# One shared four-slot tile tag for Strassen results, MLP evacuation tiles and hidden-activation loads, with restaged operand preparation

A Trainium2 kernel in Tile, reviewed for correctness before it was run.

## The reference

~~~python
import jax, jax.numpy as jnp
from jax import lax
import numpy as np
D_MODEL = 2048
BATCH = 1
SEQ = 512
DEPTH = 1
HEAD_DIM = 64
A_HEADS = 8
A_WIDTH = A_HEADS * HEAD_DIM
CHUNK = 128
B_WIDTH = 768
CONV_WIDTH = 3
DILATION_PATTERNS = ((128, 1), (512, 4), (2048, 16))
C_HEADS_PER_PATTERN = 4
C_HEADS = C_HEADS_PER_PATTERN * len(DILATION_PATTERNS)
C_WIDTH = C_HEADS * HEAD_DIM
D_MIX = A_WIDTH + B_WIDTH + C_WIDTH
PROJ_SIZES = (A_WIDTH, A_WIDTH, B_WIDTH, B_WIDTH, B_WIDTH, C_WIDTH, C_WIDTH, C_WIDTH)
PROJ_SPLITS = tuple(int(s) for s in np.cumsum(PROJ_SIZES)[:-1])
D_IN_PROJ = sum(PROJ_SIZES)
D_FF = 4 * D_MODEL
EPS = 1e-6
kernel_name = 'hymba_style_sgu_shortconv_dilated_attn'
def rms_norm(x, g):
    x32 = x.astype(jnp.float32)
    y = x32 * lax.rsqrt(jnp.mean(x32 * x32, axis=-1, keepdims=True) + EPS)
    return (y * g.astype(jnp.float32)).astype(x.dtype)
def spatial_gating(u, v, w_s, b_s):
    bsz, s = u.shape[:2]
    n_chunks = s // CHUNK
    vc = v.reshape(bsz, n_chunks, CHUNK, A_HEADS, HEAD_DIM)
    w_causal = jnp.tril(w_s)
    mixed = jnp.einsum('hij,bcjhd->bcihd', w_causal, vc) + b_s.T[None, None, :, :, None]
    return u * mixed.reshape(bsz, s, A_WIDTH)
def short_gated_conv(b_gate, c_gate, xb, w_conv):
    z = c_gate * xb
    zp = jnp.pad(z, ((0, 0), (CONV_WIDTH - 1, 0), (0, 0)))
    s = z.shape[1]
    conv = sum(w_conv[i] * zp[:, i:i + s] for i in range(CONV_WIDTH))
    return b_gate * conv
def head_rms_norm(x, g):
    x32 = x.astype(jnp.float32)
    return x32 * lax.rsqrt(jnp.mean(x32 * x32, axis=-1, keepdims=True) + EPS) * g.astype(jnp.float32)
def dilated_window_attention(q, k, v, window, dilation):
    bsz, s, h, d = q.shape
    length = s // dilation
    blk = window // dilation
    nb = -(-length // blk)
    lp = nb * blk
    def to_sub(t):
        t = t.reshape(bsz, length, dilation, h, d).transpose(0, 2, 1, 3, 4)
        t = jnp.pad(t, ((0, 0), (0, 0), (0, lp - length), (0, 0), (0, 0)))
        return t.reshape(bsz, dilation, nb, blk, h, d)
    qb = to_sub(q)
    kb = to_sub(k)
    vb = to_sub(v.astype(jnp.float32))
    pad_prev = ((0, 0), (0, 0), (1, 0), (0, 0), (0, 0), (0, 0))
    kcat = jnp.concatenate([jnp.pad(kb, pad_prev)[:, :, :-1], kb], axis=3)
    vcat = jnp.concatenate([jnp.pad(vb, pad_prev)[:, :, :-1], vb], axis=3)
    scores = jnp.einsum('brnqhd,brnkhd->brnhqk', qb, kcat) * (HEAD_DIM ** -0.5)
    qi = jnp.arange(blk)[:, None]
    kj = jnp.arange(2 * blk)[None, :]
    band = (kj >= qi) & (kj <= qi + blk)
    has_prev = jnp.arange(nb)[:, None, None] > 0
    mask = band[None] & (has_prev | (kj >= blk)[None])
    scores = jnp.where(mask[None, None, :, None], scores, -jnp.inf)
    m = jnp.max(scores, axis=-1, keepdims=True)
    e = jnp.exp(scores - m)
    den = jnp.sum(e, axis=-1, keepdims=True)
    o = jnp.einsum('brnhqk,brnkhd->brnhqd', e, vcat) / den
    lse = (m + jnp.log(den))[..., 0]
    o = o.transpose(0, 1, 2, 4, 3, 5).reshape(bsz, dilation, lp, h, d)[:, :, :length]
    o = o.transpose(0, 2, 1, 3, 4).reshape(bsz, s, h, d)
    lse = lse.transpose(0, 1, 2, 4, 3).reshape(bsz, dilation, lp, h)[:, :, :length]
    lse = lse.transpose(0, 2, 1, 3).reshape(bsz, s, h)
    return o, lse
def dilated_mixture(q, k, v, q_g, k_g):
    bsz, s = q.shape[:2]
    q = head_rms_norm(q.reshape(bsz, s, C_HEADS, HEAD_DIM), q_g)
    k = head_rms_norm(k.reshape(bsz, s, C_HEADS, HEAD_DIM), k_g)
    v = v.reshape(bsz, s, C_HEADS, HEAD_DIM)
    outs, lses = [], []
    for g, (window, dilation) in enumerate(DILATION_PATTERNS):
        sl = slice(g * C_HEADS_PER_PATTERN, (g + 1) * C_HEADS_PER_PATTERN)
        o, lse = dilated_window_attention(q[:, :, sl], k[:, :, sl], v[:, :, sl], window, dilation)
        outs.append(o)
        lses.append(lse)
    alpha = jax.nn.softmax(jnp.stack(lses, axis=0), axis=0)
    y = jnp.stack(outs, axis=0) * alpha[..., None]
    return y.transpose(1, 2, 0, 3, 4).reshape(bsz, s, C_WIDTH).astype(v.dtype)
def setup_inputs(seed: int = 0) -> dict:
    key = jax.random.key(seed)
    ks = jax.random.split(key, 12)
    n = jax.random.normal
    f32 = jnp.float32
    return {
        'x': n(ks[0], (BATCH, SEQ, D_MODEL), f32),
        'attn_norm': 1.0 + 0.02 * n(ks[1], (DEPTH, D_MODEL), f32),
        'w_in': n(ks[2], (DEPTH, D_MODEL, D_IN_PROJ), f32) * D_MODEL ** -0.5,
        'sgu_w': n(ks[3], (DEPTH, A_HEADS, CHUNK, CHUNK), f32) * CHUNK ** -0.5,
        'sgu_b': 1.0 + 0.1 * n(ks[4], (DEPTH, A_HEADS, CHUNK), f32),
        'conv_w': n(ks[5], (DEPTH, CONV_WIDTH, B_WIDTH), f32) * CONV_WIDTH ** -0.5,
        'q_norm': 1.0 + 0.02 * n(ks[6], (DEPTH, HEAD_DIM), f32),
        'k_norm': 1.0 + 0.02 * n(ks[7], (DEPTH, HEAD_DIM), f32),
        'w_out': n(ks[8], (DEPTH, D_MIX, D_MODEL), f32) * D_MIX ** -0.5,
        'mlp_norm': 1.0 + 0.02 * n(ks[9], (DEPTH, D_MODEL), f32),
        'w_mlp_in': n(ks[10], (DEPTH, D_MODEL, D_FF), f32) * D_MODEL ** -0.5,
        'w_mlp_out': n(ks[11], (DEPTH, D_FF, D_MODEL), f32) * D_FF ** -0.5,
    }
def reference(x, attn_norm, w_in, sgu_w, sgu_b, conv_w, q_norm, k_norm, w_out,
              mlp_norm, w_mlp_in, w_mlp_out):
    for l in range(DEPTH):
        h = rms_norm(x, attn_norm[l])
        p = h @ w_in[l]
        a_u, a_v, b_b, b_c, b_x, q, k, v = jnp.split(p, PROJ_SPLITS, axis=-1)
        y_a = spatial_gating(a_u, a_v, sgu_w[l], sgu_b[l])
        y_b = short_gated_conv(b_b, b_c, b_x, conv_w[l])
        y_c = dilated_mixture(q, k, v, q_norm[l], k_norm[l])
        x = x + jnp.concatenate([y_a, y_b, y_c], axis=-1) @ w_out[l]
        h = rms_norm(x, mlp_norm[l])
        x = x + jnp.square(jax.nn.relu(h @ w_mlp_in[l])) @ w_mlp_out[l]
    return x
_drawn_inputs = setup_inputs
def setup_inputs(seed=0):
    import zlib
    import numpy as np
    out = dict(_drawn_inputs(seed))
    spreads = {}
    factors = {'q_norm': 8.0, 'k_norm': 8.0, 'mlp_norm': 3.545}
    for name, (base, spread) in spreads.items():
        noise = np.random.default_rng([zlib.crc32(name.encode()), seed]).standard_normal(out[name].shape)
        drawn = base * np.exp(spread * noise) if base else spread * noise
        out[name] = __import__('jax').numpy.asarray(drawn.astype(out[name].dtype))
    for name, factor in factors.items():
        out[name] = (out[name] * factor).astype(out[name].dtype)
    return out
~~~

## The kernel before

This version passed the check below.

Parts that the change does not touch are left out, as marked.

~~~python
from collections import deque
from contextlib import ExitStack
import concourse.bass as bass
import concourse.tile as tile
from concourse import mybir
from concourse._compat import with_exitstack
from concourse.masks import make_identity
F32 = mybir.dt.float32
F32R = mybir.dt.float32r
AF = mybir.ActivationFunctionType
ALU = mybir.AluOpType
AX = mybir.AxisListType
P = 128
T = 512
TB = T // P
D = 2048
KT = D // P
DFF = 4 * D
HD = 64
EPS = 1e-6
OFF_U, OFF_VA, OFF_B, OFF_C, OFF_X, OFF_Q, OFF_K, OFF_V = 0, 512, 1024, 1792, 2560, 3328, 4096, 4864
NEG = -1e38
CHUNK_FF = 2048
KC = CHUNK_FF // P
AHEAD = 2
WARM = 8
NPAR = 60
# ... lines 28 to 43 left out
):
# ... lines 45 to 52 left out
    dram = ctx.enter_context(tc.tile_pool(name="dram", bufs=1, space=bass.MemoryType.DRAM))
    wdram = dram.tile([12, T], F32, name="wdram")
    def pool(name, bufs=1, side=None, **kw):
        return tc.tile_pool(name=name, bufs=bufs, side=side, **kw)
    cpool = ctx.enter_context(pool("consts"))
    xpool = ctx.enter_context(pool("xs"))
    wpool = ctx.enter_context(pool("wst", bufs=3))
    psm = ctx.enter_context(tc.tile_pool(name="psm", bufs=6, space=bass.MemoryType.PSUM))
    psx = ctx.enter_context(tc.tile_pool(name="psx", bufs=2, space=bass.MemoryType.PSUM))
    def main_ps(name):
        return psm.tile([P, T], F32, tag="main", name=name)
    def misc_ps(name):
        return psx.tile([P, T], F32, tag="misc", name=name)
    cnt = [0]
    def uid():
        cnt[0] += 1
        return cnt[0]
    tasks = deque()
    ordered = [False]
    def ordr(ins):
        return tc.keep_in_program_order(ins) if ordered[0] else ins
    def step():
        if tasks:
# ... lines 76 to 81 left out
    par = cpool.tile([P, NPAR], F32, name="par")
# ... lines 83 to 88 left out
    ones = cpool.tile([P, P], F32, name="ones")
    nc.gpsimd.memset(ones, 1.0)
    ident = cpool.tile([P, P], F32, name="ident")
    make_identity(nc, ident)
    scr = cpool.tile([P, 1], F32, name="scr")
# ... lines 94 to 97 left out
    xhl = xpool.tile([P, 2, KT, T], F32R, name="xhl")
    xh, xl = xhl[:, 0], xhl[:, 1]
    x1v = xhl.rearrange("p s k t -> p (s k t)").rearrange("p (k h s t) -> p k h s t", k=KT, h=2, s=2)
    rstd = cpool.tile([P, TB], F32, name="rstd")
    rstd4 = cpool.tile([P, TB], F32, name="rstd4")
    rbc = cpool.tile([P, T], F32, name="rbc")
    def load_w(src, n, first=False):
        i = uid()
        raw = wpool.tile([P, 2, T], F32, tag="raw", name=f"wr{i}")[:, :, :n]
        h = wpool.tile([P, 2, T], F32R, tag="wh", name=f"wh{i}")[:, :, :n]
        l = wpool.tile([P, 2, T], F32R, tag="wl", name=f"wl{i}")[:, :, :n]
# ... lines 109 to 117 left out
        if len(src.shape) == 4:
            for j in range(src.shape[2]):
                w = src.shape[3]
                nc.sync.dma_start(out=raw[:, :, j * w:(j + 1) * w], in_=src[:, :, j])
        else:
            nc.sync.dma_start(out=raw, in_=src)
        split(h, l, raw)
# ... lines 125 to 131 left out
    def behind(ins):
        tc.add_manual_dep(
# ... lines 134 to 139 left out
    def nat_group(src, n, stat, close, before_load=None):
        st = []
        def open_():
            i = uid()
            st.extend(main_ps(f"pn{i}_{t}")[:, :n] for t in range(TB))
        def mm(k, h, l):
            for t in range(TB):
                mm3(st[t], stat(k, t), (h, l), k == 0, k == KT - 1)
        return Group(pieces_of(src, n, list(range(KT))), mm, open_, lambda: close(st), before_load)
    def tr_group(src, nt, mov, close, order=None, before=None, tail=False):
        st = []
        order = list(range(KT)) if order is None else order
        parts = [(j, slice(0, T)) for j in range(nt)]
        if tail:
            parts[-1:] = [(nt - 1, slice(0, T // 2)), (nt - 1, slice(T // 2, T))]
        def open_():
            i = uid()
            st.extend(main_ps(f"pt{i}_{j}") for j in range(len(parts)))
            if before is not None:
                before()
# ... lines 160 to 169 left out
        if tail:
            g.parts, g.finish = parts, lambda n: close(st[n][:, parts[n][1]], *parts[n])
        return g
    def stream(groups):
        items = [(g, kp) for g in groups for kp in range(len(g.pieces))]
        loaded = {}
        def load(i):
            if i < len(items):
                g, kp = items[i]
                first = g.before_load(kp) if g.before_load is not None else None
                loaded[i] = g.load(kp) if isinstance(g, Strassen) else load_w(*g.pieces[kp], first)
        tail = groups[-1]
        for i in range(AHEAD):
            load(i)
        for i, (g, kp) in enumerate(items):
# ... lines 185 to 199 left out
            if kp == len(g.pieces) - 1:
                g.close()
        rest = [(len(tail.pieces) - 2 + n, loaded[len(items) - 2 + n]) for n in range(2)]
        for n in range(len(tail.parts)):
            for kp, (h, l) in rest:
                for k in range(2):
                    tail.mm(2 * kp + k, h[:, k], l[:, k], n)
            tail.finish(n)
    def split(dst_h, dst_l, src):
        ordr(nc.scalar.copy(out=dst_h, in_=src))
# ... lines 210 to 215 left out
    def rsqrt(dst, v, s, y):
# ... lines 217 to 219 left out
        nc.vector.scalar_tensor_tensor(out=s, in0=s, scalar=-0.5, in1=v, op0=ALU.mult, op1=ALU.mult)
        nc.vector.scalar_tensor_tensor(out=dst, in0=s, scalar=1.5, in1=y, op0=ALU.add, op1=ALU.mult)
    ms = cpool.tile([P, TB], F32, name="ms")
    tok = cpool.tile([P, TB, 2], F32, name="tok")
    DH = D // 2
    def x_tokens(i):
        t, half = divmod(i, 2)
        xn_t = p0.tile([P, DH], F32, tag="xn", name=f"xn{i}", bufs=3)
# ... lines 228 to 230 left out
    def stat_columns():
        nc.vector.tensor_tensor(out=ms, in0=tok[:, :, 0], in1=tok[:, :, 1], op=ALU.add)
        nc.vector.tensor_scalar(out=ms, in0=ms, scalar1=1.0 / D, scalar2=EPS, op0=ALU.mult, op1=ALU.add)
        rsqrt(rstd, ms, *[cpool.tile([P, TB], F32, name=f"rs_{n}") for n in "sy"])
        nc.vector.tensor_scalar(out=ms, in0=ms, scalar1=EPS, scalar2=None, op0=ALU.mult)
    def rstd_rows(spool):
        d = spool.tile([P, T], F32, name="drow")
# ... lines 238 to 243 left out
    def stat_x1():
        ssum = mlp["ssum"]
        ps = misc_ps(f"str{uid()}")
        nc.tensor.matmul(ps, lhsT=ones, rhs=ssum, start=True, stop=True)
        nc.vector.tensor_scalar(out=ssum, in0=ps, scalar1=1.0 / D, scalar2=EPS, op0=ALU.mult, op1=ALU.add)
        rsqrt(rbc, ssum, *[mlp["x1"].tile([P, T], F32, tag="sq", name=f"rsb_{n}", bufs=2) for n in "sy"])
    def stat_columns4(spool):
        d = spool.tile([P, TB, P], F32, name="d4")
        nc.vector.tensor_tensor(
            out=d, in0=rbc.rearrange("q (p b) -> q b p", b=4),
            in1=ident.unsqueeze(1).broadcast_to([P, TB, P]), op=ALU.mult,
        )
        nc.vector.tensor_reduce(out=rstd4, in_=d, axis=AX.X, op=ALU.add)
    def scaled_evac(dst, ps, t, scale):
        if t % 2:
            nc.vector.tensor_scalar(out=dst, in0=ps, scalar1=scale, scalar2=None, op0=ALU.mult)
        else:
            nc.scalar.activation(out=dst, in_=ps, func=AF.Copy, scale=scale)
    o_cm = pool("oraw", side="right")
    o_pool = o_cm.__enter__()
    oT = o_pool.tile([P, 6, T], F32, name="oT")
    md1 = o_pool.tile([P, TB, 2, 4], F32, name="md1")
    m23 = o_pool.tile([P, TB, 8], F32, name="m23")
    d23 = o_pool.tile([P, TB, 8], F32, name="d23")
# ... lines 268 to 275 left out
    def open_att():
# ... lines 277 to 280 left out
        qkT = att.tile([P, 2, 6, T], F32, name="qkT")
        v1 = [att.tile([P, TB, 4 * HD], F32R, name=f"v1{n}") for n in "hl"]
        v23 = [att.tile([P, TB, 8 * HD], F32R, name=f"v23{n}") for n in "hl"]
        mask1 = att.tile([P, 2 * P], F32, name="mask1")
        mask3 = att.tile([P, P], F32, name="mask3")
        wt = att.tile([P, 8, P], F32, name="wt")
# ... lines 287 to 289 left out
    def constants():
# ... lines 291 to 299 left out
        ind = att.tile([4, P], F32, name="ind")
# ... lines 301 to 306 left out
        nc.tensor.matmul(ps[:, :P], lhsT=ind, rhs=ind, start=True, stop=True)
        nc.vector.tensor_scalar(out=mask3, in0=ps[:, :P], scalar1=-NEG, scalar2=NEG, op0=ALU.mult, op1=ALU.add)
        nc.vector.tensor_tensor(out=mask3, in0=mask3, in1=causal, op=ALU.add)
        nc.sync.dma_start(out=wt, in_=sgu_wt)
        nc.gpsimd.affine_select(
            out=wt, in_=wt, compare_op=ALU.is_ge, fill=0.0, base=0, pattern=[[0, 8], [1, P]], channel_multiplier=-1,
        )
    def x_chunk(kp):
        xr = p0.tile([P, 2, T], F32, tag="xr", name=f"xr{kp}", bufs=2)
# ... lines 316 to 322 left out
    def x_statistics():
        squares = []
        def one(i):
            if i < 2 * TB:
                squares.append(x_tokens(i))
            if i >= 2:
                squares[i - 2]()
        for i in range(2 * TB + 2):
            tasks.extend([lambda i=i: one(i), None])
        tasks.append(stat_columns)
    def xstat(k, t):
        s = slice(t * P, (t + 1) * P)
# ... lines 335 to 337 left out
    def evac_qk(pss, which, half):
        ordered[0] = False
        gain = q_gain if which == 0 else k_gain
        if (which, half) == (0, 0):
            right["qk_pool"] = pool("qk", side="right")
            right["qk"] = right["qk_pool"].__enter__()
        qp = right["qk"]
        qn = qp.tile([P, TB, 384], F32, tag="qn", name=f"qn{which}{half}")
        ss = qp.tile([P, TB, 6], F32, tag="ss", name=f"ss{which}{half}", bufs=2)
        sqs = []
        for t in range(TB):
            sq = qp.tile([P, 384], F32, tag="sq", name=f"sq{which}{half}{t}", bufs=4)
            nc.scalar.activation(out=sq, in_=pss[t], func=AF.Square)
            nc.vector.tensor_copy(out=qn[:, t], in_=pss[t])
            sqs.append(sq)
        def sums():
            for t in range(TB):
                nc.vector.tensor_reduce(
                    out=ss[:, t], in_=sqs[t].rearrange("p (h d) -> p h d", d=HD), axis=AX.X, op=ALU.add)
        def norm():
            rs = qp.tile([P, TB * 6], F32, tag="rsq", name=f"rsq{which}{half}", bufs=2)
            ssf = ss.rearrange("p t h -> p (t h)")
            nc.vector.scalar_tensor_tensor(
                out=ss, in0=ss, scalar=1.0 / HD, in1=ms.unsqueeze(2).broadcast_to([P, TB, 6]),
                op0=ALU.mult, op1=ALU.add,
            )
            rsqrt(rs, ssf, *[qp.tile([P, TB * 6], F32, tag=f"rs{n}", name=f"rs{n}{which}{half}", bufs=2) for n in "sy"])
            qv = qn.rearrange("p t (h d) -> p (t h) d", d=HD)
            nc.vector.tensor_tensor(out=qv, in0=qv, in1=rs.unsqueeze(2).broadcast_to([P, TB * 6, HD]), op=ALU.mult)
        def transposes(j):
            pair = 3 * half + j
            ps = misc_ps(f"qt{which}{pair}")
            for t in range(TB):
                nc.tensor.transpose(ps[:, t * P:(t + 1) * P], qn[:, t, j * P:(j + 1) * P], ident)
            if pair < 2:
                nc.scalar.activation(out=qkT[:, which, pair], in_=ps, func=AF.Copy, scale=gain)
            else:
                nc.scalar.activation(
                    out=qkT[:, which, pair].rearrange("d (b p) -> d b p", b=4),
                    in_=ps.rearrange("d (p b) -> d b p", b=4), func=AF.Copy, scale=gain,
                )
        tasks.append(sums)
        if (which, half) == (0, 0):
            tasks.extend([open_att, norm, constants, lambda: rstd_rows(right["qk"]), None, lambda: stat_columns4(right["qk"])])
        else:
            tasks.append(norm)
        tasks.extend([None] * 4 + [lambda j=j: transposes(j) for j in range(3)])
        if (which, half) == (1, 1):
            tasks.append(lambda: (right.pop("qk"), close_right("qk_pool")))
    def qk_group(which, half, before_load=None):
        c0 = (OFF_Q, OFF_K)[which] + 384 * half
# ... lines 389 to 397 left out
    def close_v1(pss):
        evac_v(v1, pss, rstd)
        for u in range(len(units1) + 2):
            if u < len(units1):
                tasks.append(lambda u=u: unit_scores(units1[u]))
            tasks.append(lambda u=u: unit_rest(units1, u))
    def close_v23(pss):
        evac_v(v23, pss, rstd4)
        for u in range(len(units23) + 2):
            if u < len(units23):
                tasks.append(lambda u=u: unit_scores(units23[u]))
            tasks.append(lambda u=u: unit_rest(units23, u))
    def softmax_rows(s, ps, mask, m, den):
        nc.vector.tensor_tensor_reduce(
            out=s, in0=ps, in1=mask, scale=HD ** -0.5, scalar=3 * NEG, op0=ALU.add, op1=ALU.max, accum_out=m,
        )
        nm = att.tile([P, 1], F32, tag="nm", name=f"nm{uid()}", bufs=4)
        nc.vector.tensor_scalar(out=nm, in0=m, scalar1=-1.0, scalar2=None, op0=ALU.mult)
        nc.scalar.activation(out=s, in_=s, func=AF.Exp, bias=nm, accum_out=den)
    def unit_scores(u):
        w = len(u["blocks"]) * P
        u["s"] = s = att.tile([P, T], F32, tag="s", name=f"s{u['i']}", bufs=3)
        banks = [misc_ps(f"sc{u['i']}_{par_}") for par_ in (0, 1)]
        used = [0, 0]
        where = []
        for pair, par_ in u["heads"]:
            rows = slice(par_ * HD, par_ * HD + HD)
            dst = banks[par_][:, used[par_] * w:(used[par_] + 1) * w]
            used[par_] += 1
            nc.tensor.matmul(
                dst, lhsT=qkT[rows, 0, pair, u["qs"]:u["qs"] + P],
                rhs=qkT[rows, 1, pair, u["blocks"][0] * P:u["blocks"][0] * P + w], start=True, stop=True,
            )
            where.append(dst)
        for n, dst in enumerate(where):
            softmax_rows(s[:, n * w:(n + 1) * w], dst, u["mask"], u["m"][n], u["den"][n])
    def unit_transposes(u):
# ... lines 435 to 439 left out
        u["et"] = et = [att.tile([P, T], F32R, tag=f"et{n}", name=f"et{n}{u['i']}", bufs=2) for n in "hl"]
        split(et[0][:, :n_ * P], et[1][:, :n_ * P], ps[:, :n_ * P])
    def unit_values(u):
        nb = len(u["blocks"])
        po = misc_ps(f"po{u['i']}")
        for n in range(len(u["heads"])):
            for b in range(nb):
# ... lines 447 to 450 left out
                )
        pv = po[:HD, :len(u["heads"]) * P].rearrange("p (j n q) -> p j n q", n=2, q=P)
        nc.scalar.copy(out=u["o"][:HD], in_=pv[:, :, 0])
        nc.vector.tensor_copy(out=u["o"][HD:], in_=pv[:, :, 1])
    def unit_rest(units, u):
        if u >= 2:
# ... lines 457 to 460 left out
    def make_units():
        for a in range(TB):
            for pair in (0, 1):
                units1.append(dict(
                    i=f"1_{a}{pair}", heads=[(pair, 0), (pair, 1)], blocks=[a - 1, a] if a else [0],
                    mask=mask1 if a else causal, qs=a * P,
                    m=[md1[:, a, 0, 2 * pair + n:2 * pair + n + 1] for n in range(2)],
                    den=[md1[:, a, 1, 2 * pair + n:2 * pair + n + 1] for n in range(2)],
                    v=lambda v, n, b, pair=pair: v1[v][:, b, (2 * pair + n) * HD:(2 * pair + n + 1) * HD],
                    o=oT[:, pair:pair + 1, a * P:(a + 1) * P],
                ))
        for b in range(TB):
            for g in (0, 1):
                units23.append(dict(
                    i=f"{2 + g}_{b}", heads=[(2 + 2 * g + n // 2, n % 2) for n in range(4)], blocks=[b],
                    mask=(causal, mask3)[g], qs=b * P,
# ... lines 477 to 482 left out
    def close_va(pss):
        sg["pool"] = open_right("sgu")
        sg["va"] = va = sg["pool"].tile([P, TB, T], F32, name="va")
        for t in range(TB):
            scaled_evac(va[:, t], pss[t], t, rstd[:, t:t + 1])
        def mix(hp):
            ps = misc_ps(f"sg{hp}")
            parts = []
            for n in range(2):
                h = 2 * hp + n
                vh = va[:, :, h * HD:(h + 1) * HD]
                dst = ps[:, n * TB * HD:(n + 1) * TB * HD].rearrange("p (t d) -> p t d", t=TB)
                nc.tensor.matmul(dst, lhsT=wt[:, h], rhs=vh, start=True, stop=True)
                parts.append((vh, dst, b_sgu[:, h:h + 1]))
            for vh, dst, bias in parts:
                nc.vector.tensor_scalar(out=vh, in0=dst, scalar1=bias, scalar2=None, op0=ALU.add)
        for hp in range(4):
            tasks.append(lambda hp=hp: mix(hp))
    yc = {}
    def close_u(pss):
# ... lines 503 to 508 left out
        def transposes(t):
# ... lines 510 to 513 left out
            split(yc["yah"][:, :, ts], yc["yal"][:, :, ts], ps.rearrange("p (j q) -> p j q", j=4))
        tasks.extend([None] + [lambda t=t: transposes(t) for t in range(TB)])
        att_cm.__exit__(None, None, None)
        yc["cm"] = pool("ycb")
        ycb = yc["cm"].__enter__()
        for n in ("yah", "yal", "ych", "ycl", "ybh", "ybl"):
            yc[n] = ycb.tile([P, 4 if n[1] == "a" else 6, T], F32R, name=n)
        yc["tmp"] = open_right("tmpb")
        tasks.extend(mixture())
    def mixture():
        tmp = yc["tmp"]
        mdr = tmp.tile([8, T], F32, name="mdr")
        md = tmp.tile([P, TB, 2, 4], F32, name="md")
        mx = tmp.tile([P, TB, 4], F32, name="mx")
        wg = tmp.tile([P, TB, 3, 4], F32, name="wg")
        sm = tmp.tile([P, 3, TB, 4], F32, name="sm")
        wr = tmp.tile([12, T], F32, name="wr")
# ... lines 531 to 536 left out
        def weights():
# ... lines 538 to 548 left out
            for g in range(3):
                nc.vector.tensor_tensor(out=sm[:, g], in0=wg[:, :, g], in1=ds_[g], op=ALU.mult)
            nc.vector.tensor_tensor(out=sm[:, 0], in0=sm[:, 0], in1=sm[:, 1], op=ALU.add)
            nc.vector.tensor_tensor(out=sm[:, 0], in0=sm[:, 0], in1=sm[:, 2], op=ALU.add)
            nc.vector.reciprocal(out=sm[:, 1], in_=sm[:, 0])
            for g in range(3):
# ... lines 555 to 561 left out
        def load_weights(j):
            wb[j] = tmp.tile([P, T], F32, tag="wb", name=f"wb{j}", bufs=3)
            for n in range(2):
                nc.gpsimd.dma_start(
                    out=wb[j][n * HD:(n + 1) * HD], in_=wdram[2 * j + n:2 * j + n + 1].broadcast_to([HD, T]),
                )
        def scale(j):
# ... lines 569 to 578 left out
    def close_b(pss, j):
        pb, pc, px = pss
        tmp = yc["tmp"]
        cs = tmp.tile([P, T], F32, tag="cs", name=f"cs{j}")
        nc.vector.tensor_tensor(out=cs, in0=pc, in1=rbc, op=ALU.mult)
        z = tmp.tile([P, T], F32, tag="z", name=f"z{j}")
        nc.vector.tensor_tensor(out=z, in0=px, in1=rbc, op=ALU.mult)
        bs = tmp.tile([P, T], F32, tag="bs", name=f"bs{j}")
# ... lines 587 to 589 left out
        for sh in (1, 2):
            nc.vector.scalar_tensor_tensor(
                out=cs[:, sh:], in0=z[:, :T - sh], scalar=conv_tap(2 - sh, j), in1=cs[:, sh:], op0=ALU.mult, op1=ALU.add,
            )
        nc.vector.tensor_tensor(out=bs, in0=bs, in1=cs, op=ALU.mult)
        split(yc["ybh"][:, j], yc["ybl"][:, j], bs)
    mlp = {}
    def ymov(k):
        if k < 4:
# ... lines 599 to 602 left out
    x1d = [dram.tile([P, T], F32, name=f"x1d{n}") for n in range(KT)]
    hd = [dram.tile([P, T], F32, name=f"hd{n}") for n in range(DFF // P)]
    nch = DFF // CHUNK_FF
    def open_out(ng):
        if ng == 0:
# ... lines 608 to 610 left out
            o_cm.__exit__(None, None, None)
            mlp["x1"] = open_right("x1")
            mlp["xg"] = mlp["x1"].tile([P, KT, T], F32, name="xg")
            mlp["ssum"] = mlp["x1"].tile([P, T], F32, name="ssum")
        for j in range(4):
            n = 4 * ng + j
            nc.scalar.dma_start(out=mlp["xg"][:, n], in_=x_v[:, n])
    def close_out(pss, ng):
        xg, ssum = mlp["xg"], mlp["ssum"]
        for j in range(4):
            n = 4 * ng + j
            nc.vector.tensor_tensor(out=xg[:, n], in0=pss[j], in1=xg[:, n], op=ALU.add)
            nc.gpsimd.dma_start(out=x1d[n], in_=xg[:, n])
            sq = ssum if n == 0 else mlp["x1"].tile([P, T], F32, tag="sq", name=f"x1sq{n}", bufs=2)
            nc.scalar.activation(out=sq, in_=xg[:, n], func=AF.Square)
            if n:
                nc.vector.tensor_tensor(out=ssum, in0=ssum, in1=sq, op=ALU.add)
            split_x(
                x1v[:, n, :, 0], x1v[:, n, :, 1], xg[:, n].rearrange("p (h t) -> p h t", h=2), g_mlp[:, n:n + 1])
            tasks.append(lambda n=n: nc.scalar.activation(out=xg[:, n], in_=xg[:, n], func=AF.Copy, scale=g_mlp[:, n:n + 1]))
        if ng == 3:
            yc["cm"].__exit__(None, None, None)
            mlp["tcm"] = pool("sums")
            tt = mlp["tt"] = mlp["tcm"].__enter__().tile([P, 4, KT // 2, 2, TH], F32R, name="tt")
            xv = xg.rearrange("p (m k) (h t) -> p m k h t", k=2, h=2)
            tasks.append(stat_x1)
            tasks.extend(lambda m=m, j=j: x_sums(tt, xv, m, j) for m in range(2) for j in range(4))
    TH = T // 2
    def sub(out, a, b):
        ordr(nc.vector.tensor_tensor(out=out, in0=a, in1=b, op=ALU.subtract))
    def add(out, a, b):
        ordr(nc.vector.tensor_tensor(out=out, in0=a, in1=b, op=ALU.add))
    def x_sums(tt, xv, m, j):
        s = slice(4 * m, 4 * m + 4)
        x11, x12, x21, x22 = (xv[:, s, a, b] for a, b in ((0, 0), (0, 1), (1, 0), (1, 1)))
        out, a, b, n = [(x11, x12, x11, 0), (x12, x22, x12, 1), (x22, x22, x11, 3), (x21, x21, x22, 2)][j]
        sub(out, a, b)
        split(tt[:, n, s, 0], tt[:, n, s, 1], out)
    FACTOR = [(0, 0), (1, 0), 3, 0, 1, (1, 1), 2]
    def x1_factor(f, m):
        v = mlp["tt"][:, f, m] if isinstance(f, int) else x1v[:, 2 * m + f[0], f[1]]
        return v[:, 0], v[:, 1], v
    def hid_factor(f, m):
        if isinstance(f, int):
            return x1_factor(f, m)
        k, ts = 2 * m + f[0], slice(f[1] * TH, f[1] * TH + TH)
        return xh[:, k, ts], xl[:, k, ts], None
    def x1mov(k):
        return x1v[:, k, :, 0], x1v[:, k, :, 1]
    class Strassen:
        def __init__(self, src, c0, factor, double, finish, begin=None):
            self.src, self.c0, self.factor, self.double = src, c0, factor, double
            self.finish, self.begin = finish, begin
            self.pieces, self.open_, self.before_load = range(7), None, None
        def load(self, j):
            if j == 0:
                if "spool" not in mlp:
                    open_quarters()
                sp = mlp["spool"]
                i = self.i = uid()
                self.q = {}
                for f, k in ((0, 0), (1, 0), (1, 1), (0, 1)):
                    if k:
                        t = wpool.tile([P, KT // 2, P], F32, tag="raw", name=f"wq{i}{f}{k}")
                    else:
                        t = sp.tile([P, KT // 2, P], F32, tag="wq", name=f"wq{i}{f}{k}", bufs=3)
                    nc.sync.dma_start(out=t, in_=self.src[:, k::2, self.c0 + f * P:self.c0 + (f + 1) * P])
                    self.q[f, k] = t
            q = self.q
            if j == 0:
                self.s1, self.s2 = (mlp["spool"].tile([P, KT // 2, P], F32, tag="ws", name=f"ws{n}{self.i}", bufs=2) for n in (1, 2))
                add(self.s1, q[1, 0], q[1, 1])
            elif j == 1:
                sub(self.s2, self.s1, q[0, 0])
            elif j == 2:
                sub(q[1, 0], q[0, 0], q[1, 0])
            elif j == 3:
                sub(q[0, 1], q[0, 1], self.s2)
            src = [q[0, 0], q[0, 1], self.s2, self.s1, q[1, 0], q[0, 1], q[1, 1]][j]
            h = wpool.tile([P, KT // 2, P], F32R, tag="wh", name=f"wh{self.i}{j}")
            l = wpool.tile([P, KT // 2, P], F32R, tag="wl", name=f"wl{self.i}{j}")
            split(h, l, src)
            return h, l
        def product(self, j, h, l):
            sp, i = mlp["spool"], self.i
            if j == 0 and self.begin is not None:
                self.begin(self)
            if j == 2:
                flush()
            if j < 6:
                self.pv = main_ps(f"pt{j}{i}").rearrange("p (h t) -> p h t", h=2)
            pv, half, double = self.pv, int(j == 6), j in self.double
            for m in range(KT // 2):
                start, stop = m == 0, m == KT // 2 - 1
                bh, bl, both = self.factor(FACTOR[j], m)
                if double:
                    nc.tensor.matmul(pv, lhsT=h[:, m], rhs=both, start=start, stop=False)
                    last[0] = nc.tensor.matmul(pv[:, 1], lhsT=l[:, m], rhs=bh, start=False, stop=stop)
                else:
                    mm3(pv[:, half], (h[:, m], l[:, m]), (bh, bl), start, stop)
            def take(out, more):
                add(out, pv[:, half], more)
                if double:
                    add(out, pv[:, 1], out)
            if j == 0:
                self.c = sp.tile([P, 6, TH], F32, tag="c", name=f"c{i}")
                self.p = [sp.tile([P, TH], F32, tag=f"p{n}", name=f"p{n}{i}") for n in range(2)]
            c = self.c
            if j in (0, 3):
                p = self.p[j // 3]
                ordr(nc.scalar.copy(out=p, in_=pv[:, 0]))
                if double:
                    add(p, pv[:, 1], p)
            elif j == 1:
                take(c[:, 2], self.p[0])
            elif j == 2:
                take(c[:, 0], self.p[0])
            elif j == 4:
                take(c[:, 1], c[:, 0])
                add(c[:, 0:6:5], self.p[1].unsqueeze(1).broadcast_to([P, 2, TH]), c[:, 0:2])
            elif j == 6:
                add(c[:, 3:5], pv, c[:, 0:2])
                self.finish(self, c[:, 2:6].rearrange("p (f h) t -> p f (h t)", f=2))
    def open_quarters():
        flush()
        close_right("x1")
        mlp["spool"] = open_right("quarters")
    def hidden(c, src, rb):
        ordr(nc.vector.scalar_tensor_tensor(out=c, in0=src, scalar=0.0, in1=rb, op0=ALU.max, op1=ALU.mult))
        ordr(nc.scalar.activation(out=c, in_=c, func=AF.Square))
    def finish_in(g, c):
        hidden(c, c, rbc.unsqueeze(1).broadcast_to([P, 2, T]))
        for n in range(2):
            nc.gpsimd.dma_start(out=hd[g.c0 // P + n], in_=c[:, n])
    def c_tiles(pss, name):
        for j, ps in enumerate(pss):
            if j % 2 == 0:
                cc = mlp["spool"].tile([P, 6, TH], F32, tag="c", name=f"{name}{j}").rearrange("p (f h) t -> p f (h t)", h=2)
            yield j, ps, cc[:, j % 2]
    def close_mlp_in(pss, f0):
        for j, ps, c in c_tiles(pss, f"cn{f0}"):
            hidden(c, ps, rbc)
            nc.gpsimd.dma_start(out=hd[f0 + j], in_=c)
    def pair(name):
        return mlp["spool"].tile([P, 2, T], F32, tag="hp", name=f"{name}{uid()}", bufs=3)
    def load_pair(c, m):
        t = pair("hr")
        for n in range(2):
            nc.gpsimd.dma_start(out=t[:, n], in_=hd[c * KC + 2 * m + n])
        return t
    def sums(t):
        q = t.rearrange("p k (h t) -> p (k h) t", h=2)
        sub(q[:, 0], q[:, 1], q[:, 0])
        sub(q[:, 1], q[:, 3], q[:, 1])
        sub(q[:, 3], q[:, 3], q[:, 0])
        sub(q[:, 2], q[:, 2], q[:, 3])
        return q
    def high(dst, src):
        ordr(nc.scalar.copy(out=dst, in_=src))
    def low(dst, src, h):
        sub(dst, src, h.bitcast(F32))
    def parts_tasks(c):
        room = [load_pair(c, m) for m in range(3)]
        s = [slice(2 * m, 2 * m + 2) for m in range(8)]
        def parts(m):
            if m < 8:
                high(xh[:, s[m]], room[m])
            if m:
                low(xl[:, s[m - 1]], room[m - 1], xh[:, s[m - 1]])
                room.append(load_pair(c, (m + 2) % 8) if m < 9 else None)
        def rest(m):
            t = room[8 + m]
            q = sums(t)
            high(mlp["tt"][:, :, m, 0], q)
            return q
        kept = {}
        def even(m):
            kept[m] = rest(m)
        def odd(m):
            low(mlp["tt"][:, :, m, 1], kept[m], mlp["tt"][:, :, m, 0])
            if m + 3 < 8:
                room.append(load_pair(c, m + 3))
        out = [lambda m=m: parts(m) for m in range(9)]
        for m in range(8):
            out.extend([lambda m=m: even(m), lambda m=m: odd(m)])
        return out
    def both_tasks(c):
        room = {m: load_pair(c, m) for m in range(3)}
        kept = {}
        def tile_high(k):
            if k < KC:
                high(xh[:, k], room[k // 2][:, k % 2])
        def tile_low(k):
            if 0 <= k < KC:
                low(xl[:, k], room[k // 2][:, k % 2], xh[:, k])
        def even(m):
            tile_high(2 * m)
            tile_low(2 * m - 1)
            if m:
                kept[m - 1] = sums(room[m - 1])
                high(mlp["tt"][:, :, m - 1, 0], kept[m - 1])
        def odd(m):
            tile_high(2 * m + 1)
            tile_low(2 * m)
            if m:
                low(mlp["tt"][:, :, m - 1, 1], kept[m - 1], mlp["tt"][:, :, m - 1, 0])
                if m + 2 < KC // 2:
                    room[m + 2] = load_pair(c, m + 2)
        return [f for m in range(KC // 2 + 1) for f in (lambda m=m: even(m), lambda m=m: odd(m))]
    def open_last_in():
        ordered[0] = True
        tasks.extend([None] * 9 + parts_tasks(0))
    def finish_out(g, c):
        for n in range(2):
            nc.gpsimd.dma_start(out=x1d[g.c0 // P + n], in_=c[:, n], accum_op=ALU.add)
    def load_sum(f0):
        t = pair("acc")
        for n in range(2):
            nc.gpsimd.dma_start(out=t[:, n], in_=x1d[f0 + n])
        return t
    def begin_last(g):
        g.acc = load_sum(g.c0 // P)
    def finish_last(g, c):
        add(g.acc, c, g.acc)
        for n in range(2):
            nc.gpsimd.dma_start(out=out_v[:, g.c0 // P + n], in_=g.acc[:, n])
    def open_mlp_out(c, f0):
        if c == nch - 1:
            mlp["acc"] = [load_sum(f0), load_sum(f0 + 2)]
        elif f0:
            tasks.extend(both_tasks(c + 1))
    def close_mlp_out(pss, c, f0):
        for j, ps, t in c_tiles(pss, f"co{c}{f0}"):
            ordr(nc.scalar.copy(out=t, in_=ps))
            nc.gpsimd.dma_start(out=x1d[f0 + j], in_=t, accum_op=ALU.add)
    def close_last(pss, f0, j, ts):
        dst = mlp["acc"][j // 2][:, j % 2, ts]
        add(dst, pss, dst)
        nc.sync.dma_start(out=out_v[:, f0 + j, ts], in_=dst)
    def hmov(k):
        return xh[:, k], xl[:, k]
    groups = [
        qk_group(0, 0, x_chunk), qk_group(1, 0), qk_group(0, 1), qk_group(1, 1),
        nat_group(w_in[:, :, OFF_V:OFF_V + 256], 256, xstat, close_v1),
        nat_group(w_in[:, :, OFF_V + 256:OFF_V + 768], 512, xstat4, close_v23),
        nat_group(w_in[:, :, OFF_VA:OFF_VA + 512], 512, xstat, close_va),
        nat_group(w_in[:, :, OFF_U:OFF_U + 512], 512, xstat, close_u),
    ]
    for j in range(6):
        groups.append(tr_group(w_bcx[:, :, :, j * P:(j + 1) * P], 3, xmov, lambda pss, j=j: close_b(pss, j)))
    korder = [0, 1, 2, 3, 10, 11, 12, 13, 14, 15, 4, 5, 6, 7, 8, 9]
    for ng in range(4):
        groups.append(tr_group(
            w_out[:, :, ng * T:(ng + 1) * T], 4, ymov, lambda pss, ng=ng: close_out(pss, ng), order=korder,
            before=lambda ng=ng: open_out(ng),
        ))
    groups.append(tr_group(w1[:, :, :T], 4, x1mov, lambda pss: close_mlp_in(pss, 0)))
    for c0 in range(T, DFF - 2 * P, 2 * P):
        groups.append(Strassen(w1, c0, x1_factor, (0, 1, 3), finish_in))
    groups.append(tr_group(
        w1[:, :, DFF - 2 * P:], 2, x1mov, lambda pss: close_mlp_in(pss, DFF // P - 2), before=open_last_in,
    ))
    for c in range(nch):
        src = w2[:, c * KC:(c + 1) * KC]
        tail = c == nch - 1
        for f0 in ([0] if c == 0 else []) + [KT - 4]:
            if f0:
                for c0 in range(0 if c else T, f0 * P, 2 * P):
                    groups.append(Strassen(
                        src, c0, hid_factor, (2, 3), finish_last if tail else finish_out, begin_last if tail else None,
                    ))
            groups.append(tr_group(
                src[:, :, f0 * P:f0 * P + T], 4, hmov,
                (lambda ps, j, ts, f0=f0: close_last(ps, f0, j, ts)) if tail else lambda pss, c=c, f0=f0: close_mlp_out(pss, c, f0),
                before=lambda c=c, f0=f0: open_mlp_out(c, f0), tail=tail,
            ))
    ordered[0] = True
    stream(groups)
    close_right("quarters")
    mlp["tcm"].__exit__(None, None, None)
_INS = ['xt', 'xn', 'par', 'w_in', 'sgu_wt', 'w_out', 'w_mlp_in', 'w_mlp_out']
_OUTS = [((D, T), 'float32')]
# ... lines 893 to 904 left out
def kernel(**inputs):
# ... lines 906 to 913 left out
    for name in _INS:
        a = laid[name]
        arrays[f"in_{name}_dram"] = a
        args.append(nc.dram_tensor(f"in_{name}_dram", a.shape, _mybir.dt.from_np(a.dtype), kind="ExternalInput").ap())
    for i, (shape, dtype) in enumerate(_OUTS):
        dt = _mybir.dt.from_np(_np.dtype(dtype))
        args.append(nc.dram_tensor(f"out_{i}_dram", shape, dt, kind="ExternalOutput").ap())
# ... lines 921 to 926 left out
~~~

## The change

The change removes the separate six-block `c` tile. Strassen results and evacuated MLP blocks now live in the same `hp` pairs that carry reloaded hidden activations and accumulators, and that tag grows from three slots to four. The Strassen combinations are rewritten in place over four half-blocks, and `sums` merges two subtractions into one. The preparation tasks prefetch four pairs instead of three, and they put the sums, the high copy and the low subtraction in separate steps so that VectorE and ScalarE wait on each other less.

~~~diff
--- before.py
+++ after.py
@@ -656,8 +656,10 @@
         k, ts = 2 * m + f[0], slice(f[1] * TH, f[1] * TH + TH)
         return xh[:, k, ts], xl[:, k, ts], None
     def x1mov(k):
         return x1v[:, k, :, 0], x1v[:, k, :, 1]
+    def pair(name):
+        return mlp["spool"].tile([P, 2, T], F32, tag="hp", name=f"{name}{uid()}", bufs=4)
     class Strassen:
         def __init__(self, src, c0, factor, double, finish, begin=None):
             self.src, self.c0, self.factor, self.double = src, c0, factor, double
             self.finish, self.begin = finish, begin
@@ -712,26 +714,26 @@
                 add(out, pv[:, half], more)
                 if double:
                     add(out, pv[:, 1], out)
             if j == 0:
-                self.c = sp.tile([P, 6, TH], F32, tag="c", name=f"c{i}")
+                self.c = pair("c").rearrange("p f (h t) -> p (f h) t", h=2)
                 self.p = [sp.tile([P, TH], F32, tag=f"p{n}", name=f"p{n}{i}") for n in range(2)]
             c = self.c
             if j in (0, 3):
                 p = self.p[j // 3]
                 ordr(nc.scalar.copy(out=p, in_=pv[:, 0]))
                 if double:
                     add(p, pv[:, 1], p)
             elif j == 1:
-                take(c[:, 2], self.p[0])
+                take(c[:, 0], self.p[0])
             elif j == 2:
-                take(c[:, 0], self.p[0])
+                take(c[:, 1], self.p[0])
             elif j == 4:
-                take(c[:, 1], c[:, 0])
-                add(c[:, 0:6:5], self.p[1].unsqueeze(1).broadcast_to([P, 2, TH]), c[:, 0:2])
+                take(c[:, 2], c[:, 1])
+                add(c[:, 1:4:2], self.p[1].unsqueeze(1).broadcast_to([P, 2, TH]), c[:, 1:3])
             elif j == 6:
-                add(c[:, 3:5], pv, c[:, 0:2])
-                self.finish(self, c[:, 2:6].rearrange("p (f h) t -> p f (h t)", f=2))
+                add(c[:, 1:3], pv, c[:, 1:3])
+                self.finish(self, c.rearrange("p (f h) t -> p f (h t)", f=2))
     def open_quarters():
         flush()
         close_right("x1")
         mlp["spool"] = open_right("quarters")
@@ -744,59 +746,61 @@
             nc.gpsimd.dma_start(out=hd[g.c0 // P + n], in_=c[:, n])
     def c_tiles(pss, name):
         for j, ps in enumerate(pss):
             if j % 2 == 0:
-                cc = mlp["spool"].tile([P, 6, TH], F32, tag="c", name=f"{name}{j}").rearrange("p (f h) t -> p f (h t)", h=2)
+                cc = pair(name)
             yield j, ps, cc[:, j % 2]
     def close_mlp_in(pss, f0):
         for j, ps, c in c_tiles(pss, f"cn{f0}"):
             hidden(c, ps, rbc)
             nc.gpsimd.dma_start(out=hd[f0 + j], in_=c)
-    def pair(name):
-        return mlp["spool"].tile([P, 2, T], F32, tag="hp", name=f"{name}{uid()}", bufs=3)
     def load_pair(c, m):
         t = pair("hr")
         for n in range(2):
             nc.gpsimd.dma_start(out=t[:, n], in_=hd[c * KC + 2 * m + n])
         return t
     def sums(t):
         q = t.rearrange("p k (h t) -> p (k h) t", h=2)
-        sub(q[:, 0], q[:, 1], q[:, 0])
-        sub(q[:, 1], q[:, 3], q[:, 1])
+        sub(q[:, 0:2], q[:, 1:4:2], q[:, 0:2])
         sub(q[:, 3], q[:, 3], q[:, 0])
         sub(q[:, 2], q[:, 2], q[:, 3])
         return q
     def high(dst, src):
         ordr(nc.scalar.copy(out=dst, in_=src))
     def low(dst, src, h):
         sub(dst, src, h.bitcast(F32))
     def parts_tasks(c):
-        room = [load_pair(c, m) for m in range(3)]
+        room = [load_pair(c, m) for m in range(4)]
         s = [slice(2 * m, 2 * m + 2) for m in range(8)]
         def parts(m):
             if m < 8:
                 high(xh[:, s[m]], room[m])
             if m:
                 low(xl[:, s[m - 1]], room[m - 1], xh[:, s[m - 1]])
-                room.append(load_pair(c, (m + 2) % 8) if m < 9 else None)
-        def rest(m):
-            t = room[8 + m]
-            q = sums(t)
-            high(mlp["tt"][:, :, m, 0], q)
-            return q
+                room.append(load_pair(c, (m + 3) % 8))
         kept = {}
-        def even(m):
-            kept[m] = rest(m)
-        def odd(m):
-            low(mlp["tt"][:, :, m, 1], kept[m], mlp["tt"][:, :, m, 0])
-            if m + 3 < 8:
-                room.append(load_pair(c, m + 3))
+        def stage(m, n):
+            if n == 0:
+                kept[m] = sums(room[8 + m])
+            elif n == 1:
+                high(mlp["tt"][:, :, m, 0], kept[m])
+            else:
+                low(mlp["tt"][:, :, m, 1], kept[m], mlp["tt"][:, :, m, 0])
+                if m + 4 < 8:
+                    room.append(load_pair(c, m + 4))
         out = [lambda m=m: parts(m) for m in range(9)]
-        for m in range(8):
-            out.extend([lambda m=m: even(m), lambda m=m: odd(m)])
+        for m in range(9):
+            def even(m=m):
+                if m < 8:
+                    stage(m, 0)
+                if m:
+                    stage(m - 1, 2)
+            out.append(even)
+            if m < 8:
+                out.append(lambda m=m: stage(m, 1))
         return out
     def both_tasks(c):
-        room = {m: load_pair(c, m) for m in range(3)}
+        room = {m: load_pair(c, m) for m in range(4)}
         kept = {}
         def tile_high(k):
             if k < KC:
                 high(xh[:, k], room[k // 2][:, k % 2])
@@ -805,19 +809,20 @@
                 low(xl[:, k], room[k // 2][:, k % 2], xh[:, k])
         def even(m):
             tile_high(2 * m)
             tile_low(2 * m - 1)
-            if m:
+            if 0 <= m - 2 < 8:
+                low(mlp["tt"][:, :, m - 2, 1], kept[m - 2], mlp["tt"][:, :, m - 2, 0])
+                if m + 2 < 8:
+                    room[m + 2] = load_pair(c, m + 2)
+            if 0 <= m - 1 < 8:
                 kept[m - 1] = sums(room[m - 1])
-                high(mlp["tt"][:, :, m - 1, 0], kept[m - 1])
         def odd(m):
             tile_high(2 * m + 1)
             tile_low(2 * m)
-            if m:
-                low(mlp["tt"][:, :, m - 1, 1], kept[m - 1], mlp["tt"][:, :, m - 1, 0])
-                if m + 2 < KC // 2:
-                    room[m + 2] = load_pair(c, m + 2)
-        return [f for m in range(KC // 2 + 1) for f in (lambda m=m: even(m), lambda m=m: odd(m))]
+            if 0 <= m - 1 < 8:
+                high(mlp["tt"][:, :, m - 1, 0], kept[m - 1])
+        return [f for m in range(KC // 2 + 2) for f in (lambda m=m: even(m), lambda m=m: odd(m))][:-1]
     def open_last_in():
         ordered[0] = True
         tasks.extend([None] * 9 + parts_tasks(0))
     def finish_out(g, c):
~~~

## The check

The check is the build for the chip, then a run in the instruction-level simulator with its race detector on. The run must end, and the outputs must be finite and agree with the reference within bounds. The ways it can end:

A. it passes
B. a data race: two accesses to the same memory (SBUF, PSUM or DRAM) that nothing orders, a PSUM bank conflict among them
C. a semaphore race: a wait that different increments can meet, or an increment or clear that is not ordered with a wait and can change what the wait sees
D. deadlock or hang: instructions wait on each other for ever, whether the build finds the cycle, the simulator stops, or the run times out
E. NaN or inf turns up in an output or on the way
F. wrong values: finite, but they differ from the reference by more than the check allows
G. a read of memory that was never written or still holds another tile's data, or an access out of bounds
H. the build refuses the kernel: no space, an operand or instruction that the hardware rules do not allow, or a check of the builder such as low-precision accumulation
I. the chip stops the program with an error

## The review, before the run

**Strassen combination.** The old result was blocks 2..5 of six. In the new layout, j=1 writes `c0 = M+p0`, j=2 writes `c1`, and j=4 writes `c2 = pv + c1`. Then `c[:, 1:4:2]` receives `p1 + c1` and `p1 + c2`, and j=6 adds `pv` to blocks 1 and 2. The final order 0..3 equals the old 2..5. In the strided add, output block 3 is not an input and block 1 is read at its own position. Safe.

**`sums`.** `q[:, 0:2] = q[:, 1:4:2] - q[:, 0:2]` gives q1-q0 and q3-q1. Block 1 is read for the first half before the second half writes it. Two-source fp32 `tensor_tensor` has no two-port mode that would split the stream. Safe.

**Space and shapes.** `c` was 6 KiB and `hp` 12 KiB per partition; four pairs take 16 KiB. The rearranges merge contiguous dimensions. Safe.

**Overwriting x1 in the last input group.** xh blocks 2m and 2m+1 are x1 block m; the matching xl blocks are x1 block 8+m. The nine `None` entries imply one step per k, so `parts(m)` runs at k=9+m, after its readers. Unchanged.

**Slots of `hp`, now shared by `load_pair`, `load_sum`, `c_tiles` and Strassen `c`.** Four slots must cover every tile whose last reader lies later in the code.

- `both_tasks`: a 16-k group runs `even(0)` to `odd(7)` before `close_mlp_out`. Only room[6] and room[7] are still pending, and the close needs two pairs. This fits exactly.
- `close_mlp_out` for c=0, f0=0: 32 steps minus 9 `None` is 23 tasks, ending at `stage(6, 1)`. Only room[14] and room[15] are pending, and two pairs are needed. Fits.
- Final chunk: `g.acc` plus `c` is two per Strassen, and two `load_sum` tiles precede the tail. Fits.
- Last input group: `open_last_in` calls `parts_tasks(0)`, which at once loads room[0..3], all four slots. Sixteen steps minus nine leaves `parts(0)` to `parts(6)` before the close. `parts(m)` finishes with room[m-1] and loads room[m+3]. After `parts(6)`, room[0..5] are finished and room[6..9] are live. room[6] still awaits `low(xl[:, s[m - 1]], room[m - 1], ...)` in `parts(7)`. Then `close_mlp_in(pss, DFF // P - 2)` asks for `cc = pair(name)`, a fifth tile.

The exact step count hardly matters here. From the open until late in the `stage` tasks, every release is paired with a new load, so four pairs are always pending.

Reordering would have to rescue this by running the `low` of room[6] first. `open_last_in` sets `ordered[0] = True`. Both `hidden`'s `scalar_tensor_tensor` and `low`'s subtraction go through `ordr`, that is `tc.keep_in_program_order`, on VectorE. `hidden` comes first in the code and needs a slot. The slot comes free only after that `low`, which may not pass `hidden`. The loads of room[7..9] also precede `c` in tag order, so they cannot give way. This is a cycle over slots, which the build should report.

The old code had no such cycle, since `c` was its own tag and three loads filled three `hp` slots.

**Least trusted place:** `room = [load_pair(c, m) for m in range(4)]` in `parts_tasks`, against the pair taken in `close_mlp_in`. The remaining doubt is the hidden body of `stream`: a flush before that close would empty the queue, but the `None` padding and the flush at j == 2 argue against one.

**Races and uninitialised reads.** Tile tracks the reused slots and the DRAM tiles. All four Strassen blocks are written before `finish`.

Chances: A 11%, B 1%, C 1%, D 82%, E 0.5%, F 2%, G 1%, H 1%, I 0.5%.

Forecast: D

## The result

The version deadlocked.

~~~text
DeadlockException: Deadlock detected!
Tile wq32010_12782 (needed by I-12783, InstDMACopy from kernel.py::679) is waiting for a slot of tag 'wq' of pool 'quarters' (bufs=3); all of that tag's slots are held by wq31600_12544, wq31610_12546, wq32000_12780.
Tile wr310_12430 (needed by I-12433, InstDMACopy from kernel.py::123) is waiting for a slot of tag 'raw' of pool 'wst' (bufs=3); all of that tag's slots are held by wr303_12315, wr307_12358, wr308_12392.
Tile cn62302_12308 (needed by I-12309, InstTensorScalarPtr from kernel.py::741) is waiting for a slot of tag 'hp' of pool 'quarters' (bufs=4); all of that tag's slots are held by hr297_12266, hr298_12277, hr300_12294, hr301_12305.
If the tiles on a line above must be live at the same time, raise bufs= for their tag or give some of them another tag.
  line 926, in kernel: with _tile.TileContext(nc) as tc:
~~~

## The repair

A later version passed the same check. Against the failing version:

~~~diff
--- before.py
+++ after.py
@@ -738,25 +738,28 @@
         close_right("x1")
         mlp["spool"] = open_right("quarters")
     def hidden(c, src, rb):
         ordr(nc.vector.scalar_tensor_tensor(out=c, in0=src, scalar=0.0, in1=rb, op0=ALU.max, op1=ALU.mult))
         ordr(nc.scalar.activation(out=c, in_=c, func=AF.Square))
     def finish_in(g, c):
         hidden(c, c, rbc.unsqueeze(1).broadcast_to([P, 2, T]))
         for n in range(2):
             nc.gpsimd.dma_start(out=hd[g.c0 // P + n], in_=c[:, n])
-    def c_tiles(pss, name):
+    def c_tiles(pss, name, room=None):
+        room = room or pair
         for j, ps in enumerate(pss):
             if j % 2 == 0:
-                cc = pair(name)
+                cc = room(f"{name}{j}")
             yield j, ps, cc[:, j % 2]
+    def quarter_room(name):
+        return mlp["spool"].tile([P, KT // 2, P], F32, tag="wq", name=name, bufs=3).rearrange("p k n -> p (k n)").rearrange("p (f t) -> p f t", f=2)
     def close_mlp_in(pss, f0):
-        for j, ps, c in c_tiles(pss, f"cn{f0}"):
+        for j, ps, c in c_tiles(pss, f"cn{f0}", quarter_room if f0 else None):
             hidden(c, ps, rbc)
             nc.gpsimd.dma_start(out=hd[f0 + j], in_=c)
     def load_pair(c, m):
         t = pair("hr")
         for n in range(2):
             nc.gpsimd.dma_start(out=t[:, n], in_=hd[c * KC + 2 * m + n])
         return t
     def sums(t):
         q = t.rearrange("p k (h t) -> p (k h) t", h=2)
~~~

## Why

**The fault.** After the change, two kinds of tile meet on the four-slot tag `hp` at the close of the last input group. One kind is the evacuation tile of `close_mlp_in`, now `cc = pair(name)`. The other is the prefetched pairs of `parts_tasks`, which starts with `room = [load_pair(c, m) for m in range(4)]`. Those loads fill the tag, and for most of the task list each finished pair is replaced by a new load.

**Code order.** The last input group has 16 steps, and `open_last_in` puts nine `None` entries first, so `parts(0)` to `parts(6)` come before its close. `parts(m)` finishes `room[m-1]` and loads `room[m+3]`. After `parts(6)`, `room[6]` to `room[9]` are unfinished. Next comes the close, with the waiter `cn62302_12308`. The readers that would release the holders come after it: `low` of `room[6]` is in `parts(7)`.

**The uids confirm the count.** The waiter is "cn62" plus uid 302.
- The holders have uids 297, 298, 300 and 301, two per weight piece. They fit the loads of `parts(3)` to `parts(6)`, with 299 left for a weight load.
- From `wr303` to `wr307` there is room for three uids: one for the next group's `open_`, and one each for `parts(7)` and `parts(8)`.
- `wr308` follows `wr307` directly, because the next two tasks load nothing.
- `wr310` skips one uid, for the load in `stage(0, 2)`.

So the holders are `room[6]` to `room[9]`, and no flush ran the remaining tasks before the close.

**The cycle.** I-12309 at line 741 is the `scalar_tensor_tensor` in `hidden`, the first write of the waiter. It needs an `hp` slot. The earliest release needs `low` of `room[6]`, a VectorE subtraction later in the code. Both go through `ordr`, which is on, so `low` may not pass `hidden`. `hidden` waits for a slot held for `low`, and `low` waits behind `hidden`.

**The other two lines of the message.** Their waiters and holders carry later numbers than I-12309. The tiles `wr303`, `wr307` and `wr308` wait for `split`. Its ScalarE copy is ordered behind the `Square` in `hidden`, which needs the blocked VectorE result. The `wq` tiles belong to later Strassen groups, whose additions and subtractions are ordered on VectorE behind the same instruction. Both are best read as consequences.

**The repair.** `quarter_room if f0 else None` sends the close of the last input group to the tag `wq`; the close with `f0` equal to 0 still uses `pair`. A `wq` tile is `[P, KT // 2, P]`, 4 KiB per partition, the same size as a pair, and `quarter_room` only reshapes it. The close needs one such tile. The preceding Strassen group's `wq` readers come earlier in the code. The group after the close is a `tr_group`, so prefetching holds no `wq` tile there. This removes the edge from `hidden` to the prefetched pairs, so it is a cure.

The parameter `room=None` and `room = room or pair` only carry the choice. The `{j}` in the name is only naming. The `hp` count, the four-pair prefetch, the in-place Strassen combination and the merged `sums` stay as they were, and the later version passed with them.

**Not settled.** Two other changes fit the count at this close: three initial loads in `parts_tasks` with the matching offsets, or `bufs=5` for `hp`. Both are not run, and whether SBUF has room for a fifth pair is not shown.

## On a chip

Nothing would reach the chip, because the build stops on the deadlock before a program exists. The objection is still real: the code gives `hidden` a slot that only a later, ordered VectorE instruction can release, so a program keeping that order and those slots could not proceed. This rests on the code and the tool message; no chip run is shown.

## The review in hindsight

The review was right on the letter, the place and the mechanism. The deciding step was to count the pairs alive at the close: "After `parts(6)`, room[0..5] are finished and room[6..9] are live", followed by "a fifth tile". The message names a `cn62` tile waiting on four `hr` tiles, as forecast.

The second step that mattered was to ask whether reordering could rescue it. The review closed that by noting that `hidden` and `low` are both kept in program order on VectorE. Without that step, the full tag would have been only a suspicion.

It left a doubt about the unseen body of `stream`, where a flush might have emptied the queue. That could not be closed from the printed lines; the uids in the message close it. The review also did not trace how `raw` and `wq` would stall behind the same instruction, which the verdict did not need. Its counts for the other users of `hp` agree with the later version, which passed with those users unchanged.

## What to carry to other kernels

When a tile is moved onto a tag that a prefetch chain already uses, count the tiles whose last reader is still ahead in the code at each point where the new tile is first written. A chain that reloads on every release keeps its slots full, so an added slot that the prefetch depth also takes leaves no room for the newcomer. Then check whether the releasing reader and the waiting writer are pinned to program order on one engine: if they are, with the writer first, the scheduler cannot undo the cycle. In a deadlock report with several waits, start from the one that is earliest in code order.
